# A change to a kernel

A Trainium2 kernel in raw Bass for eight cores. Each change is traced through the code before it is run; then its result is given, and at the end why.

## The inputs

From the reference program:

~~~python
D_MODEL = 1024
BATCH = 8
SEQ = 8192
DEPTH = 1
DEC_BATCH = 32
DEC_SEQ = 2048
PAST_LEN = 128
MIX_WIDTH = D_MODEL
W_A = MIX_WIDTH // 2
W_B = MIX_WIDTH - W_A
HEAD_DIM = 64
N_HEADS_A = W_A // HEAD_DIM
N_HEADS_B = W_B // HEAD_DIM
CONV_A = 3
CONV_B = 31
RMS_EPS = 1e-6
LN_EPS = 1e-5
IN_COLS = 4 * W_A + 3 * W_B
SPLITS = (W_A, 2 * W_A, 3 * W_A, 4 * W_A, 4 * W_A + W_B, 4 * W_A + 2 * W_B)
kernel_name = "hybrid_gated_conv_conformer_encoder"
def setup_inputs(seed: int = 0) -> dict:
    key = jax.random.key(seed)
    ks = jax.random.split(key, 16)
    f32 = jnp.float32
    D = D_MODEL
    x_prompt = jax.random.normal(ks[0], (BATCH, SEQ, D), f32)
    x_sample = jax.random.normal(ks[1], (DEC_BATCH, DEC_SEQ, D), f32)
    c_prompt = jax.random.normal(ks[2], (BATCH, D), f32)
    c_sample = jax.random.normal(ks[3], (DEC_BATCH, D), f32)
    norm_g = 1.0 + 0.02 * jax.random.normal(ks[4], (DEPTH, D), f32)
    w_ada = jax.random.normal(ks[5], (DEPTH, D, 3 * D), f32) * (D ** -0.5)
    b_ada = 0.02 * jax.random.normal(ks[6], (DEPTH, 3 * D), f32)
    w_in = jax.random.normal(ks[7], (DEPTH, D, IN_COLS), f32) * (D ** -0.5)
    conv_a_w = jax.random.normal(ks[8], (DEPTH, CONV_A, W_A), f32) * (CONV_A ** -0.5)
    conv_b_w = jax.random.normal(ks[9], (DEPTH, CONV_B, W_B), f32) * (CONV_B ** -0.5)
    conv_b_b = 0.02 * jax.random.normal(ks[10], (DEPTH, W_B), f32)
    ln_g = 1.0 + 0.02 * jax.random.normal(ks[11], (DEPTH, W_B), f32)
    ln_b = 0.02 * jax.random.normal(ks[12], (DEPTH, W_B), f32)
    w_out = jax.random.normal(ks[13], (DEPTH, MIX_WIDTH, D), f32) * (MIX_WIDTH ** -0.5)
    final_g = 1.0 + 0.02 * jax.random.normal(ks[14], (D,), f32)
    return {"x_prompt": x_prompt, "x_sample": x_sample, "c_prompt": c_prompt, "c_sample": c_sample,
            "norm_g": norm_g, "w_ada": w_ada, "b_ada": b_ada, "w_in": w_in,
            "conv_a_w": conv_a_w, "conv_b_w": conv_b_w, "conv_b_b": conv_b_b,
            "ln_g": ln_g, "ln_b": ln_b, "w_out": w_out, "final_g": final_g}
~~~

## The kernel

This version passes the check below. Parts that the changes do not touch are left out, as marked.

~~~python
import contextlib
import numpy as np
import concourse.bass as bass
import concourse.mybir as mybir
from concourse.bass_utils import run_bass_kernel_spmd
F32 = mybir.dt.float32
BF16 = mybir.dt.bfloat16
AF = mybir.ActivationFunctionType
ALU = mybir.AluOpType
D = 1024
NT = 512
WA_ = 512
INC = 3584
KB = 31
KA = 3
RMS_EPS = 1e-6
LN_EPS = 1e-5
N_CORES = 8
SEQ_TILES = (16, 4, 4, 4, 4)
PH = 8
MT = 1024
SH = 5
class Tracker:
    ENGINES = ("tensor", "vector", "scalar", "gpsimd", "sync")
    def __init__(self, nc, stack):
        self.nc = nc
        self.stack = stack
        self.sems = {}
        self.count = {}
        self.streams = {e: [] for e in self.ENGINES}
        self.waited = {e: {} for e in self.ENGINES}
        self.lastw = {}
        self.readers = {}
        self.pending = {e: [] for e in self.ENGINES}
        self.nsem = 0
        self.clock = 0
        self.touch = {}
        for e in ("tensor", "vector", "scalar", "gpsimd"):
            self._sem(e)
    def _sem(self, key):
        if key not in self.sems:
            self.nsem += 1
            self.sems[key] = self.stack.enter_context(self.nc.semaphore("sm%d" % self.nsem))
# ... lines 44 to 67 left out
    def _touch(self, reads, writes):
# ... lines 69 to 71 left out
        for b in writes:
            self.touch[b] = self.clock
    def op(self, eng, fn, reads=(), writes=(), signal=True):
        self._touch(reads, writes)
        self._need(eng, self._deps(eng, reads, writes))
        self.pending[eng].append((tuple(reads), tuple(writes)))
        if signal:
            self.count[eng] += 1
            v = self.count[eng]
            sem = self.sems[eng]
            self.streams[eng].append(lambda e, fn=fn, sem=sem: fn(e).then_inc(sem, 1))
            ev = (eng, v)
            for rs, ws in self.pending[eng]:
                for b in rs:
                    self.readers.setdefault(b, []).append(ev)
                for b in ws:
                    self.lastw[b] = ev
                    self.readers[b] = []
            self.pending[eng] = []
        else:
            self.streams[eng].append(lambda e, fn=fn: fn(e))
    def dma(self, eng, fn, reads=(), writes=(), semkey=None):
        self._touch(reads, writes)
        self._sem(semkey)
        self._need(eng, self._deps(eng, reads, writes))
        self.count[semkey] += 16
        v = self.count[semkey]
        sem = self.sems[semkey]
        self.streams[eng].append(lambda e, fn=fn, sem=sem: fn(e).then_inc(sem, 16))
        ev = (semkey, v)
        for b in reads:
            self.readers.setdefault(b, []).append(ev)
        for b in writes:
            self.lastw[b] = ev
            self.readers[b] = []
        return ev
# ... lines 108 to 117 left out
class Ring:
    def __init__(self, name, bufs, tracker):
        self.name, self.bufs, self.t = name, bufs, tracker
        self.pinned = set()
    def next(self, pin=False):
        cands = [j for j in range(len(self.bufs)) if j not in self.pinned]
        j = min(cands, key=lambda j: self.t.touch.get((self.name, j), -1 + 0.001 * j))
        self.t.clock += 1
        self.t.touch[(self.name, j)] = self.t.clock
        if pin:
            self.pinned.add(j)
        return self.bufs[j], (self.name, j)
    def unpin(self, key):
        self.pinned.discard(key[1])
def build_nc(seq_tiles=SEQ_TILES):
# ... lines 133 to 135 left out
    mac_seq, mac_first, mac_last, mac_halo = [], [], [], []
    nb = 0
# ... lines 138 to 147 left out
    HC = 16 * nb
    nc = bass.Bass("TRN2", target_bir_lowering=False)
    x_d = nc.dram_tensor("x", [ntiles * NT, D], F32, kind="ExternalInput").ap()
    cT_d = nc.dram_tensor("cT", [D, nseq], F32, kind="ExternalInput").ap()
    ng_d = nc.dram_tensor("ngT", [128, 8], F32, kind="ExternalInput").ap()
    wada_d = nc.dram_tensor("w_ada", [D, 3 * D], F32, kind="ExternalInput").ap()
    badaT_d = nc.dram_tensor("b_adaT", [128, 24], F32, kind="ExternalInput").ap()
    bgate_d = nc.dram_tensor("b_gate", [nseq, D], F32, kind="ExternalInput").ap()
    win_d = nc.dram_tensor("w_in", [D, INC], F32, kind="ExternalInput").ap()
    ca_d = nc.dram_tensor("caT", [128, 4 * KA], F32, kind="ExternalInput").ap()
    wt_d = nc.dram_tensor("wtap", [128, 32 * SH * PH], F32, kind="ExternalInput").ap()
    cbb_d = nc.dram_tensor("cbb", [1, 512], F32, kind="ExternalInput").ap()
    lng_d = nc.dram_tensor("lngT", [128, 4], F32, kind="ExternalInput").ap()
    lnb_d = nc.dram_tensor("lnbT", [128, 4], F32, kind="ExternalInput").ap()
    wout_d = nc.dram_tensor("w_out", [D, D], F32, kind="ExternalInput").ap()
    fg_d = nc.dram_tensor("fg", [1, D], F32, kind="ExternalInput").ap()
    y_d = nc.dram_tensor("y", [ntiles * NT, D], F32, kind="ExternalOutput").ap()
    gate_d = nc.dram_tensor("gate_scratch", [nseq, D], F32).ap()
    u_d = nc.dram_tensor("u_scratch", [2, 512, PH, 128], BF16).ap()
    uh_d = nc.dram_tensor("uh_scratch", [512, PH, 2 * max(nb, 1)], BF16).ap()
    wg_d = nc.dram_tensor("wg_scratch", [max(nseq - 1, 1), 128, 8 * D], BF16).ap()
    wc_d = nc.dram_tensor("wc_scratch", [8, 128, 4 * SH * 128], BF16).ap()
    x_v = x_d.rearrange("(m n r) d -> m r n d", n=128, r=PH)
    y_v = y_d.rearrange("(m n r) d -> m r n d", n=128, r=PH)
    with contextlib.ExitStack() as st:
        def sb(name, shape, dt):
            return st.enter_context(nc.sbuf_tensor(name, shape, dt))
        def ps(name, shape, dt):
            return st.enter_context(nc.psum_tensor(name, shape, dt))
        T = Tracker(nc, st)
        w_in_sb = sb("w_in_sb", [128, 8, INC], BF16)
        w_out_sb = sb("w_out_sb", [128, 8, D], BF16)
        WC = Ring("wc", [sb("wc%d" % i, [128, 4 * SH * 128], BF16) for i in range(2)], T)
        V = sb("V", [128, 32, 132], BF16)
        VH = sb("VH", [128, 32, 2 * max(nb, 1)], BF16)
        u_sb = sb("u_sb", [128, 4, NT], BF16)
        t1 = sb("t1", [128, 4, 2, 6, 128], BF16)
        t1L = sb("t1L", [128, 4, 1], BF16)
        t1H = sb("t1H", [128, 4, max(nb, 1)], BF16)
        ga = sb("ga", [128, 4, PH, 128], BF16)
        gb = sb("gb", [128, 4, PH, 128], BF16)
        XN = Ring("xn", [sb("xn%d" % i, [128, PH, 128], BF16) for i in range(2)], T)
        BR = Ring("br", [sb("br%d" % i, [128, PH, 128], BF16) for i in range(2)], T)
        SQ = Ring("sq", [sb("sq%d" % i, [128, NT], BF16) for i in range(2)], T)
        cbb_bc = sb("cbb_bc", [128, 512], F32)
        mask = sb("mask", [128, 16], F32)
# ... lines 194 to 212 left out
        LS = Ring("ls", [sb("ls%d" % i, [128, 4, PH], F32) for i in range(4)], T)
        XB = Ring("xb", [sb("xb%d" % i, [128, D + 1], F32) for i in range(6)], T)
        TPT = [sb("tp%d" % i, [128, NT + 2], F32) for i in range(5)]
        TP = Ring("tp", [t[:, 0:NT] for t in TPT], T)
        WS = Ring("ws", [sb("ws%d" % i, [128, 256], F32) for i in range(3)], T)
        PB = Ring("pb", [ps("pb%d" % i, [128, NT], F32) for i in range(8)], T)
# ... lines 219 to 224 left out
        def small_load(t, d, key):
            T.dma("sync", lambda e: e.dma_start(out=t[:], in_=d), writes=[key], semkey=("ld", key))
# ... lines 227 to 236 left out
                                                 base=0, pattern=[[-8, 16]], channel_multiplier=1), reads=["mask"], writes=["mask"])
        T.op("gpsimd", lambda e: e.affine_select(out=mask[:], in_=mask[:], compare_op=ALU.is_ge, fill=0.0,
                                                 base=7, pattern=[[8, 16]], channel_multiplier=-1), reads=["mask"], writes=["mask"])
        T.op("vector", lambda e: e.memset(scT[:], 0.0), writes=["scT"])
        T.op("scalar", lambda e: e.activation(out=scT[:, :, 0:nseq], in_=cT_sb[:], func=AF.Silu), reads=["cT", "scT"], writes=["scT"])
        win_order = [(blk, kh) for blk in (5, 4, 0, 2, 3, 1, 6) for kh in range(2)]
        win_st = [(ga[:].rearrange("p j r n -> p (j r n)").bitcast(F32), [("ga", j, q) for j in range(4) for q in range(2)]),
                  (V[:].rearrange("p g c -> p (g c)")[:, 0:4096].bitcast(F32), [("V", j) for j in range(4)] + ["Vl", "Vr"]),
                  (w_out_sb[:].rearrange("p k c -> p (k c)")[:, 0:4096].bitcast(F32), [("w_out", kc, c) for kc in range(4) for c in range(4)])]
        def win_load(n):
            blk, kh = win_order[n]
            st_, keys = win_st[n % 3]
            T.dma("sync", lambda e: e.dma_start(out=st_.rearrange("p (k c) -> p k c", k=4),
                                                in_=win_d[kh * 512:(kh + 1) * 512, blk * NT:(blk + 1) * NT].rearrange("(k p) c -> p k c", p=128)),
                  writes=keys, semkey=("wl", n % 3))
        def win_round(n, eng="gpsimd"):
            blk, kh = win_order[n]
            st_, keys = win_st[n % 3]
            T.op(eng, lambda e: e.tensor_copy(out=w_in_sb[:, 4 * kh:4 * kh + 4, blk * NT:(blk + 1) * NT], in_=st_.rearrange("p (k c) -> p k c", k=4)),
                 reads=keys, writes=[("w_in", blk, kh)])
# ... lines 257 to 335 left out
        def turn_tile(i):
            hT, s = hTb[i % 2], mac_seq[i // 2]
            for kc in range(8):
# ... lines 339 to 342 left out
                T.op("vector", lambda e, pt=pt, kc=kc: e.tensor_scalar(out=hT[:, kc, :], in0=pt[:, 0:NT], scalar1=gsT[:, kc, s:s + 1],
                                                                       scalar2=shT[:, kc, s:s + 1], op0=ALU.mult, op1=ALU.add),
                     reads=[pkey, "gsT", "shT"], writes=[("hT", i % 2, kc)])
        def mod_load(kc, third, pin=False, after=()):
            xbuf, xkey = XB.next(pin=pin)
            T.dma("sync", lambda e: e.dma_start(out=xbuf[:, 0:D], in_=wada_d[kc * 128:(kc + 1) * 128, third * D:(third + 1) * D]),
# ... lines 349 to 400 left out
            T.op("vector", lambda e, kc=kc: e.tensor_scalar(out=hTb[0][:, kc, :], in0=hTb[0][:, kc, :], scalar1=gsT[:, kc, 0:1],
                                                            scalar2=shT[:, kc, 0:1], op0=ALU.mult, op1=ALU.add),
                 reads=[("hT", 0, kc), "gsT", "shT"], writes=[("hT", 0, kc)])
        wtap = gb[:].rearrange("p j r n -> p (j r n)").bitcast(F32)[:, 0:32 * SH * PH]
        gbkeys = [("gb", j, q) for j in range(4) for q in range(2)]
        for n in range(5):
            win_round(n)
# ... lines 408 to 412 left out
        def hTh(k):
            return t1[:, k // 2, 1, 0:3, :].rearrange("p r n -> p (r n)")[:, 192 * (k % 2):192 * (k % 2) + HC]
# ... lines 415 to 430 left out
        def halo_turn():
            for k2 in range(8):
                pb, pkey = PB.next()
                pt = pb[:].bitcast(BF16)
                for n, (c0, nrow, xbuf, xkey, xnf, xnkey, keys) in enumerate(hal):
                    pe_transpose(xnf[0:nrow, k2 * 128:(k2 + 1) * 128], xnkey, nrow, pt, pkey, 16 * c0, n == len(hal) - 1)
                T.op("scalar", lambda e, pt=pt, k2=k2: e.activation(out=hTh(k2), in_=pt[:, 0:HC], func=AF.Copy),
                     reads=[pkey], writes=[("hh", k2)] + Vkeys)
            for c0, nrow, xbuf, xkey, xnf, xnkey, keys in hal:
                XN.unpin(xnkey)
            segs = {}
            for m, b in enumerate(mac_halo):
                if b is not None:
                    lo, hi = segs.get(mac_seq[m], (16 * b, 16 * b))
                    segs[mac_seq[m]] = (min(lo, 16 * b), max(hi, 16 * b + 16))
            hkeys = [("hh", kc) for kc in range(8)]
            for mt_, op in ((gsT, ALU.mult), (shT, ALU.add)):
                for s, (lo, hi) in segs.items():
                    hv = t1[:, :, 1, 0:3, :].rearrange("p j r n -> p j (r n)").rearrange("p j (k c) -> p j k c", k=2)[:, :, :, lo:hi]
                    T.op("gpsimd", lambda e, mt_=mt_, op=op, s=s, lo=lo, hi=hi, hv=hv: e.tensor_tensor(
                        out=hv, in0=hv, in1=mt_[:, :, s:s + 1].rearrange("p (j k) s -> p j k s", j=4).to_broadcast([128, 4, 2, hi - lo]), op=op),
                        reads=hkeys + ["gsT", "shT"], writes=hkeys + Vkeys)
        NWC = 4 * SH * 128
        wc_stage = [(w[:], [("wc", n)]) for n, w in enumerate(WC.bufs)]
        wflat = w_out_sb[:].rearrange("p k c -> p (k c)")
        for n in (2, 0, 1):
            wc_stage.append((wflat[:, n * NWC:(n + 1) * NWC], [("w_out", kc, c) for kc in range(8) for c in range(4)
                                                              if n * NWC < kc * D + c * 256 + 256 and kc * D + c * 256 < (n + 1) * NWC]))
        wc_slot = {}
        wt2 = []
        def taps_keep():
            wt2.extend(TP.next(pin=True))
            T.op("vector", lambda e: e.tensor_copy(out=wt2[0][:, 0:480], in_=wtap[:, 800:1280]), reads=gbkeys, writes=[wt2[1]])
        def taps(h):
            return wtap[:, h * 160:(h + 1) * 160] if h < 5 else wt2[0][:, (h - 5) * 160:(h - 4) * 160]
        def wc_build(h, eng):
            w, keys = wc_stage[h] if h < 5 else wc_stage[h - 5]
            T.op(eng, lambda e: e.tensor_tensor(
                out=w.rearrange("p (a c) -> p a c", c=16), in0=taps(h).unsqueeze(2).to_broadcast([128, 160, 16]),
                in1=mask[:].unsqueeze(1).to_broadcast([128, 160, 16]), op=ALU.mult), reads=(gbkeys if h < 5 else [wt2[1]]) + ["mask"], writes=keys)
            wc_slot[h] = (w, keys, None)
        def wc_store(h):
            w, keys = wc_stage[h] if h < 5 else wc_stage[h - 5]
            T.dma("sync", lambda e: e.dma_start(out=wc_d[h], in_=w), reads=keys, writes=[("wcd", h)], semkey=("wcs", h))
        def wc_load(h):
            w, wkey = WC.next(pin=True)
            T.dma("sync", lambda e: e.dma_start(out=w[:], in_=wc_d[h]), reads=[("wcd", h)], writes=[wkey], semkey=("wcl", wkey[1]))
            wc_slot[h] = (w, [wkey], wkey)
        gate_st = {}
        def gate_load(kc, after=()):
            gate_st[kc] = mod_load(kc, 2, pin=True, after=after)
        def gate_piece(kc):
            if kc == 0:
                gate_st["bank"] = PB.next(pin=True)
                gate_st["bias"] = TP.next(pin=True)
                bb, bk = gate_st["bias"]
                for q in range(4):
                    T.dma("sync", lambda e, q=q: e.dma_start(out=bb[32 * q:32 * q + nseq, 0:256], in_=bgate_d[:, q * 256:(q + 1) * 256]),
                          writes=[(bk, q)] + ([bk] if q == 0 else []), semkey=("gb", q))
            bank, bkey = gate_st["bank"]
            xbuf, xkey = gate_st[kc]
            for q in range(4):
                T.op("tensor", lambda e, q=q: e.matmul(
                    bank[32 * q:32 * q + 32, 0:256], lhsT=scT[:, kc, :], rhs=xbuf[:, q * 256:(q + 1) * 256],
                    start=(kc == 0), stop=(kc == 7), tile_position=(0, 32 * q)),
                    reads=["scT", xkey], writes=[bkey], signal=(q == 3))
            XB.unpin(xkey)
            if kc == 7:
                bb, bk = gate_st["bias"]
                for q in range(4):
                    T.op("vector", lambda e, q=q: e.tensor_tensor(out=bb[32 * q:32 * q + nseq, 0:256], in0=bank[32 * q:32 * q + nseq, 0:256],
                                                                  in1=bb[32 * q:32 * q + nseq, 0:256], op=ALU.add),
                         reads=[bkey, bk, (bk, q)], writes=[(bk, q)])
                    T.dma("sync", lambda e, q=q: e.dma_start(out=gate_d[:, q * 256:(q + 1) * 256], in_=bb[32 * q:32 * q + nseq, 0:256]),
                          reads=[bk, (bk, q)], writes=[("gate_d", q)], semkey=("st_gate", q))
                TP.unpin(bk)
                PB.unpin(bkey)
        def load_gate(s):
            T.dma("sync", lambda e: e.dma_start(out=gate_bc[:], in_=gate_d[s:s + 1, :].partition_broadcast(128)),
                  reads=[("gate_d", q) for q in range(4)], writes=["gate_bc"], semkey="ld_gate")
        def mm1(i, col0, n=NT):
            bank, bkey = PB.next()
            blk = col0 // NT
# ... lines 514 to 526 left out
            return bank, bkey
        def act_to(t, tkey, bank, bkey, func, scale=1.0, n=NT):
            T.op("scalar", lambda e: e.activation(out=t[:, 0:n], in_=bank[:, 0:n], func=func, scale=scale), reads=[bkey], writes=[tkey])
        def u_mul(j, t, tkey, bank, bkey):
            T.op("vector", lambda e: e.scalar_tensor_tensor(out=u_sb[:, j, :], in0=t[:], scalar=1.0, in1=bank[:], op0=ALU.add, op1=ALU.mult),
                 reads=[tkey, bkey], writes=[("u", j)])
        def t1_mul(i, j, t, tkey, bank, bkey):
            q = i % 2
            T.op("vector", lambda e: e.tensor_tensor(out=t1[:, j, q, 1:5, :].rearrange("p r n -> p (r n)"), in0=bank[:], in1=t[:], op=ALU.mult),
                 reads=[tkey, bkey], writes=[("t1", j, q)])
        ready = set()
        def gated_rows(grp, m, q, j):
            if m == nmac - 1 and q == 1:
                return hTb[0][:, 4 * grp + j, :], ("hT", 0, 4 * grp + j)
            return (gb if grp else ga)[:, j, 4 * q:4 * q + 4, :].rearrange("p r n -> p (r n)"), ("gb" if grp else "ga", j, q)
        def ga_mul(i, j, t, tkey, bank, bkey):
            q = i % 2
            gv, gkey = gated_rows(0, i // 2, q, j)
            T.op("vector", lambda e: e.tensor_tensor(out=gv, in0=bank[:], in1=t[:], op=ALU.mult), reads=[tkey, bkey], writes=[gkey])
        KIND = {"glu": (5, 4, AF.Tanh, 0.5), "a1": (0, 2, AF.Copy, 1.0), "a2": (3, 1, AF.Silu, 1.0)}
        def second(kind, i, j, t, tkey, bank, bkey):
            if kind == "glu":
                u_mul(j, t, tkey, bank, bkey)
            elif kind == "a1":
                t1_mul(i, j, t, tkey, bank, bkey)
            else:
                ga_mul(i, j, t, tkey, bank, bkey)
# ... lines 554 to 564 left out
        def pair(kind, i, j):
            pair_half(kind, i, j, 0)
            pair_half(kind, i, j, 1)
        def pair_all(kind, i, mid=None):
            ba, bb_, func, scale = KIND[kind]
            held = []
# ... lines 571 to 582 left out
        def halo_pair(kind, j):
            ba, bb_, func, scale = KIND[kind]
            if True:
                bank, bkey = mm1(None, ba * NT + j * 128, HC)
                t, tkey = TP.next()
                act_to(t, tkey, bank, bkey, func, scale, HC)
                bank2, bkey2 = mm1(None, bb_ * NT + j * 128, HC)
                if kind == "glu":
                    uh, uhkey = halo_u
                    T.op("vector", lambda e, j=j, t=t, bank2=bank2: e.scalar_tensor_tensor(
                        out=uh[:, j * HC:(j + 1) * HC].rearrange("p (s n) -> p n s", s=PH), in0=t[:, 0:HC].rearrange("p (n s) -> p n s", s=PH),
                        scalar=1.0, in1=bank2[:, 0:HC].rearrange("p (n s) -> p n s", s=PH), op0=ALU.add, op1=ALU.mult),
                        reads=[tkey, bkey2], writes=[(uhkey, j)] + ([uhkey] if j == 0 else []))
                    T.dma("sync", lambda e, j=j: e.dma_start(out=uh_d[j * 128:(j + 1) * 128],
                                                             in_=uh[:, j * HC:(j + 1) * HC].rearrange("p (s n) -> p s n", s=PH)),
                          reads=[uhkey, (uhkey, j)], writes=[("uhd", j)], semkey=("uh", j))
                else:
                    T.op("vector", lambda e, j=j, t=t, bank2=bank2: e.tensor_tensor(
                        out=t1H[:, j, :], in0=bank2[:, 0:HC].rearrange("p (b t) -> p b t", t=16)[:, :, 0],
                        in1=t[:, 0:HC].rearrange("p (b t) -> p b t", t=16)[:, :, 0], op=ALU.mult),
                        reads=[tkey, bkey2], writes=["t1H"])
        def halo_back():
            for j in range(4):
                T.dma("sync", lambda e, j=j: e.dma_start(out=VH[:, 8 * j:8 * j + 8, :],
                                                         in_=uh_d[j * 128:(j + 1) * 128].rearrange("(g c) s n -> (c s) g n", c=16)),
                      reads=[("uhd", j)], writes=[("VH", j)], semkey=("vh", j))
        def u_store(i, j):
            m, q = divmod(i, 2)
            T.dma("sync", lambda e: e.dma_start(out=u_d[m % 2, j * 128:(j + 1) * 128, 4 * q:4 * q + 4, :],
                                                in_=u_sb[:, j, :].rearrange("p (s n) -> p s n", s=4)),
                  reads=[("u", j)], writes=[("ud", m % 2, q, j)], semkey=("us", q, j))
        def v_left(m):
            if mac_first[m]:
                T.op("gpsimd", lambda e: e.memset(V[:, :, 0:2], 0.0), writes=["Vl"])
            else:
                T.op("gpsimd", lambda e: e.tensor_copy(out=V[:, :, 0:2], in_=V[:, :, 128:130]), reads=[("V", j) for j in range(4)], writes=["Vl"])
        def v_right(m):
            b = mac_halo[m]
            if b is None:
                T.op("gpsimd", lambda e: e.memset(V[:, :, 130:132], 0.0), writes=["Vr"])
            else:
                T.op("gpsimd", lambda e: e.tensor_copy(out=V[:, :, 130:132], in_=VH[:, :, 2 * b:2 * b + 2]), reads=[("VH", j) for j in range(4)], writes=["Vr"])
        def v_load(m, j):
            T.dma("sync", lambda e: e.dma_start(out=V[:, 8 * j:8 * j + 8, 2:130],
                                                in_=u_d[m % 2, j * 128:(j + 1) * 128].rearrange("(g c) s n -> (c s) g n", c=16)),
                  reads=[("ud", m % 2, 0, j), ("ud", m % 2, 1, j)], writes=[("V", j)], semkey=("vl", j))
        lnq = []
        def spare(ring):
            return len(ring.bufs) - len(ring.pinned)
# ... lines 632 to 639 left out
        def conv(m, h):
            j = h // 2
            bank, bkey = PB.next(pin=True)
            w, wkeys, wkey = wc_slot.pop(h)
            for g in range(4):
                for k in range(SH):
                    T.op("tensor", lambda e, g=g, k=k: e.matmul(
                        bank[:, g * 128:(g + 1) * 128], lhsT=V[:, 4 * h + g, k:k + 128], rhs=w[:, (g * SH + k) * 128:(g * SH + k + 1) * 128],
                        start=(k == 0), stop=(k == SH - 1)),
                        reads=wkeys + [("V", j), "Vl", "Vr"], writes=[bkey], signal=(g == 3 and k == SH - 1))
            if wkey is not None:
                WC.unpin(wkey)
            ob = []
# ... lines 653 to 656 left out
            sqb = []
            def o3():
                return ob[0].rearrange("p (r c) -> p r c", r=PH)
            cb = cbb_bc[:, h * 64:(h + 1) * 64].rearrange("p (g c) -> p g c", g=4).unsqueeze(1).to_broadcast([128, PH, 4, 16])
            def bc(k):
                return ls[:, k, :].unsqueeze(2).to_broadcast([128, PH, 64])
            def evac():
                if spare(TP) < 2:
                    return False
                ob.extend(TP.next(pin=True))
                o4 = ob[0].rearrange("p (r g c) -> p r g c", r=PH, g=4)
                T.op("vector", lambda e: e.tensor_tensor(out=o4, in0=bank[:].rearrange("p (g r c) -> p r g c", g=4, r=PH), in1=cb, op=ALU.add),
                     reads=[bkey, "cbb"], writes=[ob[1]])
                PB.unpin(bkey)
            def mean():
                T.op("vector", lambda e: e.reduce_sum(out=ls[:, 0, :], in_=o3(), axis=mybir.AxisListType.X), reads=[ob[1]], writes=[lskey])
# ... lines 673 to 711 left out
                    def f():
                        if (m, q, j) not in zdone or spare(TP) < 2:
                            return False
                        br, brkey = got
                        tts[q] = TP.next(pin=True)
                        tt, ttkey = tts[q]
                        T.op("scalar", lambda e: e.activation(out=tt, in_=br[:, 4 * q:4 * q + 4, :].rearrange("p r n -> p (r n)"), func=AF.Silu,
                                                              scale=lng[:, j:j + 1], bias=lnb[:, j:j + 1]),
                             reads=[brkey, "lng", "lnb"], writes=[ttkey])
                        if q == 1:
                            BR.unpin(brkey)
                        return None
                    return f
                def gated(q):
                    def f():
                        tt, ttkey = tts[q]
                        gv, gkey = gated_rows(1, m, q, j)
                        T.op("vector", lambda e: e.tensor_tensor(out=gv, in0=gv, in1=tt, op=ALU.mult),
                             reads=[ttkey, gkey], writes=[gkey])
                        ready.add((1, m, q, j))
                        TP.unpin(ttkey)
                        return None
# ... lines 734 to 762 left out
        def conv_a(m, q, j, eng="vector"):
# ... lines 764 to 766 left out
            def tap0():
# ... lines 768 to 771 left out
                T.op(eng, lambda e: e.tensor_scalar(out=acc, in0=tv[:, 0:NT], scalar1=caT[:, j * KA:j * KA + 1], scalar2=None, op0=ALU.mult),
                     reads=tr, writes=[akey])
            def tap(k):
                acc, akey = box
                T.op(eng, lambda e, k=k: e.scalar_tensor_tensor(out=acc, in0=tv[:, k * 128:k * 128 + NT],
# ... lines 777 to 839 left out
        def last_of_seq(m):
            return mac_last[m] and m + 1 < nmac
# ... lines 842 to 850 left out
        CONV = (14, 17, 20, 23, 25, 27, 29, 31)
        PERIOD_1 = list(range(40, 44)) + list(range(8, 16)) + list(range(24, 36))
        CONV_0 = tuple(PERIOD_1[p] for p in (0, 1, 3, 5, 7, 9, 11, 14))
        LAST = (9, 11, 13, 15, 33, 35, 25, 26)
        def period(i, ev, lo=0):
            m, q = divmod(i, 2)
            pm = m - 1
            for f in ev.get(lo - 1, ()):
                f()
            order = list(range(lo, 36))
            if i == 1:
                order = PERIOD_1
            if i == ntiles - 1:
                order = list(range(16)) + list(range(32, 36)) + list(range(24, 32))
            for g in order:
                if g < 8:
                    j, h = divmod(g, 2)
                    pair_half("glu", i, j, h)
                elif g < 16:
                    j, h = divmod(g - 8, 2)
                    pair_half("a1", i, j, h)
                elif g < 24:
                    if pm >= 0:
                        d_group(pm, q, g - 16)
                elif g < 32:
                    j, h = divmod(g - 24, 2)
                    pair_half("a2", i, j, h)
                elif g < 36:
                    zb(i, g - 32)
                else:
                    zb(i - 1, g - 40)
                for f in ev.get(g, ()):
                    f()
        def events(i):
            m, q = divmod(i, 2)
            pm = m - 1
            nxt = i + 1 if i + 1 < ntiles else None
            last = i == ntiles - 1
            ev = {}
            def at(g, f, *a):
                ev.setdefault(g, []).append(lambda: f(*a))
            if q == 1 and i > 1:
                at(-1, v_left, m)
                at(-1, v_right, m)
                at(-1, t1_rows1, m)
            for j in range(4):
                if i > 1:
                    at(2 * j + 1, u_store, i, j)
                    if q == 1:
                        at(2 * j + 5, v_load, m, j)
            if q == 1 and i > 1:
                at(15, t1_rows0, m)
            if q == 1:
                cg = LAST if last else CONV if i > 1 else CONV_0
                if i > 1:
                    at(5, wc_load, 0)
                    at(5, wc_load, 1)
                for n, g in enumerate(cg):
                    at(g, conv, m, n)
                    if n + 2 < 8 and i > 1:
                        at(g, wc_load, n + 2)
            if nxt is not None and i > 1:
                for n in range(6):
                    at(1 + 2 * n, a_next, nxt, n)
                for n in range(8):
                    at(24 + n, h_mod, nxt, n)
            if pm >= 0:
                for sub in range(4):
                    if last:
                        continue
                    at((-1, -1, 9, 11)[sub], d_load, pm, q, sub)
                    at(18 + 2 * sub, d_pow)
                    at(20 + 2 * sub, d_finish)
                    at(22 + 2 * sub, y_store)
                if q == 1 and last_of_seq(pm) and not last:
                    for k in range(4):
                        at(25 + 2 * k, wg_load, mac_seq[m], k)
                if q == 0:
                    for j in range(4):
                        at(2 * j, conv_a, pm, 0, j)
                        at(25 + 2 * j, conv_a, pm, 1, j)
            if last:
                for j in range(4):
                    at(32 + j, conv_a, m, 0, j)
                    if j < 2:
                        at(25 + 2 * j, conv_a, m, 1, j)
            if i + 2 < ntiles and i > 0:
                for sub in range(4):
                    at((27, 29, 31, 33)[sub] if pm >= 0 else 32 + sub, a_load, i + 2, (sub,))
            return ev
# ... lines 941 to 962 left out
                wc_build(j, "vector")
        if nb:
            halo_turn()
        for j in range(4):
            v_load(0, j)
        taps_keep()
        wc_build(3, "vector")
        wc_build(4, "vector")
        for n in range(3):
            gate_load(n)
        for j in range(3):
            pair("a2", 0, j)
        if nb:
# ... lines 976 to 981 left out
        T.dma("sync", lambda e: e.dma_start(out=cbb_bc[:], in_=cbb_d.partition_broadcast(128)), writes=["cbb"], semkey="ld_cbb")
        T.dma("sync", lambda e: e.dma_start(out=fg_bc[:], in_=fg_d.partition_broadcast(128)), writes=["fg_bc"], semkey="ld_fg")
        if nb:
            for j in range(4):
                halo_pair("a1", j)
        gate_piece(0)
        gate_load(6)
        BR.unpin(halo_u[1])
        v_left(0)
        v_right(0)
        pair("a2", 0, 3)
        gate_piece(1)
        gate_load(7)
        ev = events(1)
        def at(g, f, *a):
            ev.setdefault(g, []).insert(0, lambda: f(*a))
        P = PERIOD_1
# ... lines 999 to 1074 left out
    m.update(shared)
    return m
def _wtap(w):
    out = np.zeros((16, PH, 32, SH, PH), np.float32)
    wg = w.reshape(KB, 32, 16)
    for s in range(PH):
        for m in range(SH):
            for r in range(PH):
                tap = PH * (m - 2) + s - r + 15
                if 0 <= tap < KB:
                    out[:, s, :, m, r] = wg[tap].T
    return np.ascontiguousarray(out.reshape(128, 32 * SH * PH))
def _shared(norm_g, w_ada, b_ada, w_in, conv_a_w, conv_b_w, conv_b_b, ln_g, ln_b, w_out, final_g):
    f = lambda a: np.ascontiguousarray(np.asarray(a, dtype=np.float32))
    return {
        "ngT": f(np.asarray(norm_g)[0].reshape(8, 128).T),
        "w_ada": f(np.asarray(w_ada)[0]),
        "b_adaT": f(np.asarray(b_ada)[0].reshape(24, 128).T),
        "b_gate": f(np.asarray(b_ada)[0][2 * D:].reshape(1, D).repeat(5, axis=0)),
        "w_in": f(np.asarray(w_in)[0]),
        "caT": f(np.asarray(conv_a_w)[0].reshape(KA, 4, 128).transpose(2, 1, 0).reshape(128, 4 * KA)),
        "wtap": _wtap(np.asarray(conv_b_w, dtype=np.float32)[0]),
        "cbb": f(np.asarray(conv_b_b)[0].reshape(1, 512)),
        "lngT": f(np.asarray(ln_g)[0].reshape(4, 128).T),
        "lnbT": f(np.asarray(ln_b)[0].reshape(4, 128).T),
        "w_out": f(np.asarray(w_out)[0]),
        "fg": f(np.asarray(final_g).reshape(1, D)),
    }
# ... lines 1103 to 1120 left out
~~~

## The check

Each version is built for the chip and then run in the instruction-level simulator with its race detector on. The run must end, and the outputs must be finite and agree with the reference within bounds. A version can fail by a data race, a semaphore race, a deadlock, NaN or inf, wrong values, a read of memory that it has not written, or a refusal by the build. The simulator fills memory that was never written with NaN and refuses most reads of bytes that still belong to an earlier tile.

## Change 1, to the kernel above

~~~diff
--- before.py
+++ after.py
@@ -19,7 +19,9 @@
 SEQ_TILES = (16, 4, 4, 4, 4)
 PH = 8
 MT = 1024
-SH = 5
+SH = 3
+NTP = 8 * SH * PH
+NWC = 8 * NTP
 class Tracker:
     ENGINES = ("tensor", "vector", "scalar", "gpsimd", "sync")
     def __init__(self, nc, stack):
@@ -155,7 +157,7 @@
     bgate_d = nc.dram_tensor("b_gate", [nseq, D], F32, kind="ExternalInput").ap()
     win_d = nc.dram_tensor("w_in", [D, INC], F32, kind="ExternalInput").ap()
     ca_d = nc.dram_tensor("caT", [128, 4 * KA], F32, kind="ExternalInput").ap()
-    wt_d = nc.dram_tensor("wtap", [128, 32 * SH * PH], F32, kind="ExternalInput").ap()
+    wt_d = nc.dram_tensor("wtap", [128, 8 * NTP], F32, kind="ExternalInput").ap()
     cbb_d = nc.dram_tensor("cbb", [1, 512], F32, kind="ExternalInput").ap()
     lng_d = nc.dram_tensor("lngT", [128, 4], F32, kind="ExternalInput").ap()
     lnb_d = nc.dram_tensor("lnbT", [128, 4], F32, kind="ExternalInput").ap()
@@ -166,7 +168,7 @@
     u_d = nc.dram_tensor("u_scratch", [2, 512, PH, 128], BF16).ap()
     uh_d = nc.dram_tensor("uh_scratch", [512, PH, 2 * max(nb, 1)], BF16).ap()
     wg_d = nc.dram_tensor("wg_scratch", [max(nseq - 1, 1), 128, 8 * D], BF16).ap()
-    wc_d = nc.dram_tensor("wc_scratch", [8, 128, 4 * SH * 128], BF16).ap()
+    wc_d = nc.dram_tensor("wc_scratch", [8, 128, NWC], BF16).ap()
     x_v = x_d.rearrange("(m n r) d -> m r n d", n=128, r=PH)
     y_v = y_d.rearrange("(m n r) d -> m r n d", n=128, r=PH)
     with contextlib.ExitStack() as st:
@@ -177,10 +179,11 @@
         T = Tracker(nc, st)
         w_in_sb = sb("w_in_sb", [128, 8, INC], BF16)
         w_out_sb = sb("w_out_sb", [128, 8, D], BF16)
-        WC = Ring("wc", [sb("wc%d" % i, [128, 4 * SH * 128], BF16) for i in range(2)], T)
-        V = sb("V", [128, 32, 132], BF16)
-        VH = sb("VH", [128, 32, 2 * max(nb, 1)], BF16)
-        u_sb = sb("u_sb", [128, 4, NT], BF16)
+        WC = Ring("wc", [sb("wc%d" % i, [128, NWC], BF16) for i in range(2)], T)
+        V = sb("V", [128, 48, 132], BF16)
+        VL = sb("VL", [128, 64, 2], BF16)
+        VH = sb("VH", [128, 64, 2 * max(nb, 1)], BF16)
+        u_sb = sb("u_sb", [128, 2, NT], BF16)
         t1 = sb("t1", [128, 4, 2, 6, 128], BF16)
         t1L = sb("t1L", [128, 4, 1], BF16)
         t1H = sb("t1H", [128, 4, max(nb, 1)], BF16)
@@ -237,11 +240,12 @@
                                                  base=0, pattern=[[-8, 16]], channel_multiplier=1), reads=["mask"], writes=["mask"])
         T.op("gpsimd", lambda e: e.affine_select(out=mask[:], in_=mask[:], compare_op=ALU.is_ge, fill=0.0,
                                                  base=7, pattern=[[8, 16]], channel_multiplier=-1), reads=["mask"], writes=["mask"])
+        T.op("vector", lambda e: e.tensor_tensor(out=mask[:, 0:8], in0=mask[:, 0:8], in1=mask[:, 8:16], op=ALU.add), reads=["mask"], writes=["mask"])
         T.op("vector", lambda e: e.memset(scT[:], 0.0), writes=["scT"])
         T.op("scalar", lambda e: e.activation(out=scT[:, :, 0:nseq], in_=cT_sb[:], func=AF.Silu), reads=["cT", "scT"], writes=["scT"])
         win_order = [(blk, kh) for blk in (5, 4, 0, 2, 3, 1, 6) for kh in range(2)]
         win_st = [(ga[:].rearrange("p j r n -> p (j r n)").bitcast(F32), [("ga", j, q) for j in range(4) for q in range(2)]),
-                  (V[:].rearrange("p g c -> p (g c)")[:, 0:4096].bitcast(F32), [("V", j) for j in range(4)] + ["Vl", "Vr"]),
+                  (V[:].rearrange("p g c -> p (g c)")[:, 0:4096].bitcast(F32), [(k, n) + hf for n in range(3) for k, hf in (("V", (0,)), ("V", (1,)), ("Vl", ()), ("Vr", ()))]),
                   (w_out_sb[:].rearrange("p k c -> p (k c)")[:, 0:4096].bitcast(F32), [("w_out", kc, c) for kc in range(4) for c in range(4)])]
         def win_load(n):
             blk, kh = win_order[n]
@@ -401,7 +405,7 @@
             T.op("vector", lambda e, kc=kc: e.tensor_scalar(out=hTb[0][:, kc, :], in0=hTb[0][:, kc, :], scalar1=gsT[:, kc, 0:1],
                                                             scalar2=shT[:, kc, 0:1], op0=ALU.mult, op1=ALU.add),
                  reads=[("hT", 0, kc), "gsT", "shT"], writes=[("hT", 0, kc)])
-        wtap = gb[:].rearrange("p j r n -> p (j r n)").bitcast(F32)[:, 0:32 * SH * PH]
+        wtap = gb[:].rearrange("p j r n -> p (j r n)").bitcast(F32)[:, 0:8 * NTP]
         gbkeys = [("gb", j, q) for j in range(4) for q in range(2)]
         for n in range(5):
             win_round(n)
@@ -450,27 +454,27 @@
                     T.op("gpsimd", lambda e, mt_=mt_, op=op, s=s, lo=lo, hi=hi, hv=hv: e.tensor_tensor(
                         out=hv, in0=hv, in1=mt_[:, :, s:s + 1].rearrange("p (j k) s -> p j k s", j=4).to_broadcast([128, 4, 2, hi - lo]), op=op),
                         reads=hkeys + ["gsT", "shT"], writes=hkeys + Vkeys)
-        NWC = 4 * SH * 128
         wc_stage = [(w[:], [("wc", n)]) for n, w in enumerate(WC.bufs)]
         wflat = w_out_sb[:].rearrange("p k c -> p (k c)")
-        for n in (2, 0, 1):
+        for n in (3, 4, 2, 0, 1):
             wc_stage.append((wflat[:, n * NWC:(n + 1) * NWC], [("w_out", kc, c) for kc in range(8) for c in range(4)
                                                               if n * NWC < kc * D + c * 256 + 256 and kc * D + c * 256 < (n + 1) * NWC]))
         wc_slot = {}
         wt2 = []
         def taps_keep():
-            wt2.extend(TP.next(pin=True))
-            T.op("vector", lambda e: e.tensor_copy(out=wt2[0][:, 0:480], in_=wtap[:, 800:1280]), reads=gbkeys, writes=[wt2[1]])
+            t, tkey = TP.next(pin=True)
+            wt2.extend((TPT[tkey[1]][:].bitcast(BF16), tkey))
+            T.op("vector", lambda e: e.tensor_copy(out=wt2[0][:, 0:4 * NTP], in_=wtap[:, 4 * NTP:8 * NTP]), reads=gbkeys, writes=[wt2[1]])
         def taps(h):
-            return wtap[:, h * 160:(h + 1) * 160] if h < 5 else wt2[0][:, (h - 5) * 160:(h - 4) * 160]
+            return wtap[:, h * NTP:(h + 1) * NTP] if h < 4 else wt2[0][:, (h - 4) * NTP:(h - 3) * NTP]
         def wc_build(h, eng):
-            w, keys = wc_stage[h] if h < 5 else wc_stage[h - 5]
+            w, keys = wc_stage[h % 7]
             T.op(eng, lambda e: e.tensor_tensor(
-                out=w.rearrange("p (a c) -> p a c", c=16), in0=taps(h).unsqueeze(2).to_broadcast([128, 160, 16]),
-                in1=mask[:].unsqueeze(1).to_broadcast([128, 160, 16]), op=ALU.mult), reads=(gbkeys if h < 5 else [wt2[1]]) + ["mask"], writes=keys)
+                out=w.rearrange("p (a c) -> p a c", c=8), in0=taps(h).unsqueeze(2).to_broadcast([128, NTP, 8]),
+                in1=mask[:, 0:8].unsqueeze(1).to_broadcast([128, NTP, 8]), op=ALU.mult), reads=(gbkeys if h < 4 else [wt2[1]]) + ["mask"], writes=keys)
             wc_slot[h] = (w, keys, None)
         def wc_store(h):
-            w, keys = wc_stage[h] if h < 5 else wc_stage[h - 5]
+            w, keys = wc_stage[h % 7]
             T.dma("sync", lambda e: e.dma_start(out=wc_d[h], in_=w), reads=keys, writes=[("wcd", h)], semkey=("wcs", h))
         def wc_load(h):
             w, wkey = WC.next(pin=True)
@@ -527,9 +531,14 @@
             return bank, bkey
         def act_to(t, tkey, bank, bkey, func, scale=1.0, n=NT):
             T.op("scalar", lambda e: e.activation(out=t[:, 0:n], in_=bank[:, 0:n], func=func, scale=scale), reads=[bkey], writes=[tkey])
-        def u_mul(j, t, tkey, bank, bkey):
-            T.op("vector", lambda e: e.scalar_tensor_tensor(out=u_sb[:, j, :], in0=t[:], scalar=1.0, in1=bank[:], op0=ALU.add, op1=ALU.mult),
-                 reads=[tkey, bkey], writes=[("u", j)])
+        def u_buf(i, j):
+            if i < 2 and j >= 2:
+                return SQ.bufs[j - 2][:], ("sq", j - 2)
+            return u_sb[:, j % 2, :], ("u", j % 2)
+        def u_mul(i, j, t, tkey, bank, bkey):
+            u, ukey = u_buf(i, j)
+            T.op("vector", lambda e: e.scalar_tensor_tensor(out=u, in0=t[:], scalar=1.0, in1=bank[:], op0=ALU.add, op1=ALU.mult),
+                 reads=[tkey, bkey], writes=[ukey])
         def t1_mul(i, j, t, tkey, bank, bkey):
             q = i % 2
             T.op("vector", lambda e: e.tensor_tensor(out=t1[:, j, q, 1:5, :].rearrange("p r n -> p (r n)"), in0=bank[:], in1=t[:], op=ALU.mult),
@@ -546,7 +555,7 @@
         KIND = {"glu": (5, 4, AF.Tanh, 0.5), "a1": (0, 2, AF.Copy, 1.0), "a2": (3, 1, AF.Silu, 1.0)}
         def second(kind, i, j, t, tkey, bank, bkey):
             if kind == "glu":
-                u_mul(j, t, tkey, bank, bkey)
+                u_mul(i, j, t, tkey, bank, bkey)
             elif kind == "a1":
                 t1_mul(i, j, t, tkey, bank, bkey)
             else:
@@ -603,29 +612,48 @@
                         reads=[tkey, bkey2], writes=["t1H"])
         def halo_back():
             for j in range(4):
-                T.dma("sync", lambda e, j=j: e.dma_start(out=VH[:, 8 * j:8 * j + 8, :],
-                                                         in_=uh_d[j * 128:(j + 1) * 128].rearrange("(g c) s n -> (c s) g n", c=16)),
+                T.dma("sync", lambda e, j=j: e.dma_start(out=VH[0:64, 16 * j:16 * j + 16, :],
+                                                         in_=uh_d[j * 128:(j + 1) * 128].rearrange("(g c) s n -> (c s) g n", c=8)),
                       reads=[("uhd", j)], writes=[("VH", j)], semkey=("vh", j))
+        def halo_copy():
+            T.dma("sync", lambda e: e.dma_start(out=VH[64:128], in_=VH[0:64]), reads=[("VH", j) for j in range(4)], writes=["VH1"], semkey="vh1")
         def u_store(i, j):
             m, q = divmod(i, 2)
+            u, ukey = u_buf(i, j)
             T.dma("sync", lambda e: e.dma_start(out=u_d[m % 2, j * 128:(j + 1) * 128, 4 * q:4 * q + 4, :],
-                                                in_=u_sb[:, j, :].rearrange("p (s n) -> p s n", s=4)),
-                  reads=[("u", j)], writes=[("ud", m % 2, q, j)], semkey=("us", q, j))
-        def v_left(m):
+                                                in_=u.rearrange("p (s n) -> p s n", s=4)),
+                  reads=[ukey], writes=[("ud", m % 2, q, j)], semkey=("us", q, j))
+        def vs(m, j):
+            n = (4 * m + j) % 3
+            return n, V[:, 16 * n:16 * n + 16, :]
+        def v_left(m, j):
+            n, v = vs(m, j)
             if mac_first[m]:
-                T.op("gpsimd", lambda e: e.memset(V[:, :, 0:2], 0.0), writes=["Vl"])
+                T.op("gpsimd", lambda e: e.memset(v[:, :, 0:2], 0.0), writes=[("Vl", n)])
             else:
-                T.op("gpsimd", lambda e: e.tensor_copy(out=V[:, :, 0:2], in_=V[:, :, 128:130]), reads=[("V", j) for j in range(4)], writes=["Vl"])
-        def v_right(m):
+                T.op("gpsimd", lambda e: e.tensor_copy(out=v[:, :, 0:2], in_=VL[:, 16 * j:16 * j + 16, :]), reads=[("VL", j)], writes=[("Vl", n)])
+        def v_right(m, j):
+            n, v = vs(m, j)
             b = mac_halo[m]
-            if b is None:
-                T.op("gpsimd", lambda e: e.memset(V[:, :, 130:132], 0.0), writes=["Vr"])
-            else:
-                T.op("gpsimd", lambda e: e.tensor_copy(out=V[:, :, 130:132], in_=VH[:, :, 2 * b:2 * b + 2]), reads=[("VH", j) for j in range(4)], writes=["Vr"])
+            for hf in range(2):
+                p, c = slice(64 * hf, 64 * hf + 64), slice(130 - hf, 132 - hf)
+                if b is None:
+                    T.op("vector", lambda e, p=p, c=c: e.memset(v[p, :, c], 0.0), writes=[("Vr", n)])
+                else:
+                    T.op("vector", lambda e, p=p, c=c: e.tensor_copy(out=v[p, :, c], in_=VH[p, 16 * j:16 * j + 16, 2 * b:2 * b + 2]),
+                         reads=["VH1" if hf else ("VH", j)], writes=[("Vr", n)])
         def v_load(m, j):
-            T.dma("sync", lambda e: e.dma_start(out=V[:, 8 * j:8 * j + 8, 2:130],
-                                                in_=u_d[m % 2, j * 128:(j + 1) * 128].rearrange("(g c) s n -> (c s) g n", c=16)),
-                  reads=[("ud", m % 2, 0, j), ("ud", m % 2, 1, j)], writes=[("V", j)], semkey=("vl", j))
+            n, v = vs(m, j)
+            for hf in range(2):
+                T.dma("sync", lambda e, hf=hf: e.dma_start(out=v[64 * hf:64 * hf + 64, :, 2 - hf:130 - hf],
+                                                           in_=u_d[m % 2, j * 128:(j + 1) * 128].rearrange("(g c) s n -> (c s) g n", c=8)),
+                      reads=[("ud", m % 2, 0, j), ("ud", m % 2, 1, j), ("Vl", n)], writes=[("V", n, hf)],
+                      semkey=("vl", n, hf))
+        def v_keep(m, j):
+            if not mac_last[m]:
+                n, v = vs(m, j)
+                T.op("gpsimd", lambda e: e.tensor_copy(out=VL[:, 16 * j:16 * j + 16, :], in_=v[:, :, 128:130]),
+                     reads=[("V", n, 0), ("V", n, 1), ("Vr", n)], writes=[("VL", j)])
         lnq = []
         def spare(ring):
             return len(ring.bufs) - len(ring.pinned)
@@ -641,12 +669,13 @@
             j = h // 2
             bank, bkey = PB.next(pin=True)
             w, wkeys, wkey = wc_slot.pop(h)
-            for g in range(4):
-                for k in range(SH):
-                    T.op("tensor", lambda e, g=g, k=k: e.matmul(
-                        bank[:, g * 128:(g + 1) * 128], lhsT=V[:, 4 * h + g, k:k + 128], rhs=w[:, (g * SH + k) * 128:(g * SH + k + 1) * 128],
+            n, v = vs(m, j)
+            for g in range(8):
+                for k, off in enumerate((0, 2, 3)):
+                    T.op("tensor", lambda e, g=g, k=k, off=off: e.matmul(
+                        bank[:, g * 64:(g + 1) * 64], lhsT=v[:, 8 * (h % 2) + g, off:off + 128], rhs=w[:, (g * SH + k) * 64:(g * SH + k + 1) * 64],
                         start=(k == 0), stop=(k == SH - 1)),
-                        reads=wkeys + [("V", j), "Vl", "Vr"], writes=[bkey], signal=(g == 3 and k == SH - 1))
+                        reads=wkeys + [("V", n, 0), ("V", n, 1), ("Vl", n), ("Vr", n)], writes=[bkey], signal=(g == 7 and k == SH - 1))
             if wkey is not None:
                 WC.unpin(wkey)
             ob = []
@@ -657,15 +686,15 @@
             sqb = []
             def o3():
                 return ob[0].rearrange("p (r c) -> p r c", r=PH)
-            cb = cbb_bc[:, h * 64:(h + 1) * 64].rearrange("p (g c) -> p g c", g=4).unsqueeze(1).to_broadcast([128, PH, 4, 16])
+            cb = cbb_bc[:, h * 64:(h + 1) * 64].rearrange("p (g c) -> p g c", g=8).unsqueeze(1).to_broadcast([128, PH, 8, 8])
             def bc(k):
                 return ls[:, k, :].unsqueeze(2).to_broadcast([128, PH, 64])
             def evac():
                 if spare(TP) < 2:
                     return False
                 ob.extend(TP.next(pin=True))
-                o4 = ob[0].rearrange("p (r g c) -> p r g c", r=PH, g=4)
-                T.op("vector", lambda e: e.tensor_tensor(out=o4, in0=bank[:].rearrange("p (g r c) -> p r g c", g=4, r=PH), in1=cb, op=ALU.add),
+                o4 = ob[0].rearrange("p (r g c) -> p r g c", r=PH, g=8)
+                T.op("vector", lambda e: e.tensor_tensor(out=o4, in0=bank[:].rearrange("p (g r c) -> p r g c", g=8, r=PH), in1=cb, op=ALU.add),
                      reads=[bkey, "cbb"], writes=[ob[1]])
                 PB.unpin(bkey)
             def mean():
@@ -890,13 +919,14 @@
             def at(g, f, *a):
                 ev.setdefault(g, []).append(lambda: f(*a))
             if q == 1 and i > 1:
-                at(-1, v_left, m)
-                at(-1, v_right, m)
+                for j in range(3):
+                    at(-1, v_left, m, j)
+                    at(-1, v_right, m, j)
                 at(-1, t1_rows1, m)
             for j in range(4):
                 if i > 1:
                     at(2 * j + 1, u_store, i, j)
-                    if q == 1:
+                    if q == 1 and j < 3:
                         at(2 * j + 5, v_load, m, j)
             if q == 1 and i > 1:
                 at(15, t1_rows0, m)
@@ -907,8 +937,14 @@
                     at(5, wc_load, 1)
                 for n, g in enumerate(cg):
                     at(g, conv, m, n)
+                    if n % 2 == 0:
+                        at(g, v_keep, m, n // 2)
                     if n + 2 < 8 and i > 1:
                         at(g, wc_load, n + 2)
+                    if n == 1:
+                        at(g, v_left, m, 3)
+                        at(g, v_right, m, 3)
+                        at(g, v_load, m, 3)
             if nxt is not None and i > 1:
                 for n in range(6):
                     at(1 + 2 * n, a_next, nxt, n)
@@ -963,7 +999,8 @@
                 wc_build(j, "vector")
         if nb:
             halo_turn()
-        for j in range(4):
+        for j in range(3):
+            v_left(0, j)
             v_load(0, j)
         taps_keep()
         wc_build(3, "vector")
@@ -982,13 +1019,14 @@
         T.dma("sync", lambda e: e.dma_start(out=cbb_bc[:], in_=cbb_d.partition_broadcast(128)), writes=["cbb"], semkey="ld_cbb")
         T.dma("sync", lambda e: e.dma_start(out=fg_bc[:], in_=fg_d.partition_broadcast(128)), writes=["fg_bc"], semkey="ld_fg")
         if nb:
+            halo_copy()
             for j in range(4):
                 halo_pair("a1", j)
         gate_piece(0)
         gate_load(6)
         BR.unpin(halo_u[1])
-        v_left(0)
-        v_right(0)
+        for j in range(3):
+            v_right(0, j)
         pair("a2", 0, 3)
         gate_piece(1)
         gate_load(7)
@@ -1075,15 +1113,16 @@
     m.update(shared)
     return m
 def _wtap(w):
-    out = np.zeros((16, PH, 32, SH, PH), np.float32)
-    wg = w.reshape(KB, 32, 16)
-    for s in range(PH):
-        for m in range(SH):
-            for r in range(PH):
-                tap = PH * (m - 2) + s - r + 15
-                if 0 <= tap < KB:
-                    out[:, s, :, m, r] = wg[tap].T
-    return np.ascontiguousarray(out.reshape(128, 32 * SH * PH))
+    out = np.zeros((2, 8, PH, 64, SH, PH), np.float32)
+    wg = w.reshape(KB, 64, 8)
+    for hf, shifts in enumerate(((0, 2, None), (1, 3, 4))):
+        for m, k in enumerate(shifts):
+            for s in range(PH):
+                for r in range(PH):
+                    tap = -1 if k is None else PH * (k - 2) + s - r + 15
+                    if 0 <= tap < KB:
+                        out[hf, :, s, :, m, r] = wg[tap].T
+    return np.ascontiguousarray(out.reshape(128, 8 * NTP))
 def _shared(norm_g, w_ada, b_ada, w_in, conv_a_w, conv_b_w, conv_b_b, ln_g, ln_b, w_out, final_g):
     f = lambda a: np.ascontiguousarray(np.asarray(a, dtype=np.float32))
     return {
~~~

### Trace

1. Hunks in order.
- `SH = 3`, `NTP` = 8·3·8 = 192, `NWC` = 1536.
- `wt_d` [128, 1536] and `wc_d` [8, 128, 1536].
- SBUF: `wc` 1536 wide, `V` [128,48,132] (three slots), new `VL`, `VH` [128,64,2nb], `u_sb` two slots.
- New vector add folds `mask[:, 8:16]` into `mask[:, 0:8]`.
- `win_st` gets keys `("V",n,hf)`, `("Vl",n)`, `("Vr",n)`.
- `wtap` 1536 wide; five `w_out_sb` stages; `wt2` a bf16 view of `TPT`; `wc_stage[h % 7]`.
- `u_buf` borrows `SQ.bufs` for i<2, j≥2.
- `halo_back`, `halo_copy`, `vs`, `v_left`, `v_right`, `v_load`, `v_keep`: two partition halves, shifted by one column.
- `conv`: 8 groups × offsets (0,2,3), 64 columns each; `cb` and `o4` use g=8.
- `events` and the prologue: per-slot `v_left`/`v_right`/`v_load`, `v_keep`, `halo_copy`.
- `_wtap` re-laid for two halves.

2. Space, bytes per partition. `wc`: 2·5120 → 2·3072, −4096. `V`: 8448 → 12672, +4224. `VL`: +256. `u_sb`: 4096 → 2048, −2048. `VH`: nb counts halo boundaries, 7+4·1 = 11 if every non-last macro tile has one, so 1408 → 2816, +1408. Net −256. The total cannot be formed from the printed lines, but it does not grow. `wt2` needs 768 bf16 of 1028; stage 4 ends at 7680 ≤ 8192; `wtap` takes 1536 of 2048 fp32.

3. Arithmetic. Half 0 holds block n at column n+2, half 1 at column n+1. Output block n at offset 0 reads block n−2 (half 0) and n−1 (half 1): shifts 0 and 1. Offset 2 reads n and n+1: shifts 2 and 3. Offset 3 reads n+1 (weight zero, `None`) and n+2: shift 4. This equals `((0, 2, None), (1, 3, 4))`. The mask selects c = p//8; after the fold partition 64+8c+s selects c, matching `(c s)` in both halves. Weight index (g, k, r, c) gives (g·3+k)·64, as `rhs` slices it. Groups in one bank run one after another: `start` at g+1 clears bits only after group g has finished, and data stays.

4. Columns read per half. Half 0 reads 0..130: left 0:2, load 2:130, right 130:132. Half 1 reads 0..130: column 0 from left, 1:129 load, 129:131 right. `v_keep` copies 128:130: half 0 gets blocks 126, 127; half 1 column 128 holds block 127, which lands in column 0 of the next tile. Every read column has a writer.

5. Overlap of `v_left` and the half-1 load at column 1. `v_left` writes `v[:, :, 0:2]` on all partitions; the hf=1 DMA writes `1:129`. `v_load` lists `("Vl", n)` among its reads, so it waits for `v_left`. The next `v_left` on that slot writes `("Vl", n)`, whose readers include the earlier load DMAs and the `conv` matmuls. Both directions are closed. `v_right` touches 130:132 and 129:131, disjoint from the loads; `v_keep` reads `("Vr", n)` for half-1 column 129.

6. Slot rotation. m=0: slots 0,1,2,0; m=1: 1,2,0,1; m=2: 2,0,1,2. Slot for j=3 equals j=0. It is refilled at n=1, after `conv` h=0, h=1 and `v_keep(m,0)` (n=0) are traced. `u_store(i,3)` at event 7 precedes `CONV[1]`=17 and `LAST[1]`=11. In the last tile `v_load(m,1)` at 7 and `(m,2)` at 9 precede `conv` h=2 at 13. `v_left(m,3)` reads `VL` j=3 at n=1, before `v_keep(m,3)` rewrites it at n=6. For i=1 the n=1 event is `PERIOD_1[1]`=41, which is in the order. The rotation holds.

7. `u_sb` with two slots. For i≥2, `u_mul` j=2 (g=5) writes `("u",0)` after `u_store` j=0 (g=1) read it under that key. For i<2 the stores are in lines left out; `SQ` keys `("sq", 0/1)` match the ring's.

8. `halo_copy` reads `("VH", j)` and writes `"VH1"`; `v_right` hf=1 reads `"VH1"`. The call to `halo_back` is left out (976–981). Partition start 64 with 64 partitions is the same on input and output of the vector copy.

9. First writes to `V` after staging. `win_st[1]` covers bytes of groups 0..30 and part of 31, under the new keys for all three slots. The moved `v_left(0, j)` writes `("Vl", n)`, so it waits for the last `win_round` traced on those keys.

10. `Vkeys`. The printed `halo_turn` writes `[("hh", k2)] + Vkeys` and `hkeys + Vkeys`. Its definition is left out and no hunk touches it. The bytes written there are `t1`, not `V`, so a stale name costs no ordering of `V` bytes by the printed lines. In the passing version those writes stood just before `v_load(0, j)`; any wait the loads drew from them is on `t1` writers, and the loads keep their waits on `("ud", ...)` and the staging keys.

11. Stage index. `wc_stage` has 2+5 = 7 entries: h=0,1 ring buffers; h=2..6 regions 3,4,2,0,1; h=7 → ring buffer 0. Before, h=5,6,7 mapped to entries 0,1,2. Is an early build placed on the `w_in` staging, `w_out_sb` elements 0:4096? h=2 uses 4608:6144 and h=3 uses 6144:7680, both clear. h=4 uses 3072:4608, and its keys include `("w_out",3,c)`, which `win_st[2]` also names; before, h=3 and h=4 used 0:2560 and 2560:5120 at the same place. The trace order is therefore compatible.

12. Lifetimes of h=5,6,7. h=7 overwrites ring buffer 0 under `("wc",0)`, read by `conv` h=0 and `wc_store(0)`; formerly h=5 took that buffer, so it is free by then if builds go in order. h=5 and h=6 now sit in `w_out_sb` 0:3072, where only h=3 and h=4 sat before (h=7 at 5120:7680). If the left-out schedule (999–1074) fills `w_out_sb` low rows after `conv` h=4 but before h=5 or 6 is built or consumed, weights would be clobbered. The new order mirrors the old (top region early, low regions late), but the old last user of `w_out_sb` was h=7, so a fill after all convolutions of the high rows is implied only for those rows. The deciding lines are not printed.

13. `taps(4)` now reads `wt2`; `taps_keep()` precedes `wc_build(4)`. `wc_build(3)` reads `gbkeys` at the same place. The copy fp32 → bf16 of taps equals the rounding the bf16 `w` applies, as mask is 0 or 0.5, a power of two. The bf16 view reaches bytes 0..1535 of `TPT`, inside the pinned tile. `wg_load` and `wg_mul` are left out.

14. Neighbours. The two `v_right` vector writes share `("Vr", n)` and disjoint partitions; `lastw` takes the later count on the same semaphore, covering the first. Each `v_load` half has its own semaphore `("vl", n, hf)`, one DMA in flight, since the next waits on readers of the slot. Three semaphores are added net (six `vl` against four, plus `vh1`). The mask fold reads and writes `"mask"` after the gpsimd selects. `VH` loads with 64 partitions × 16 groups stay far below the descriptor limit.

15. Weighing. The printed lines show correct taps, full column coverage and keyed ordering. The riskiest new access is column 1 of half 1, written by `v_left` and then the DMA, closed by `("Vl", n)` in the reads of `v_load`. Remaining risk lies in unprinted scheduling around `w_out_sb` stages and `Vkeys`. The forecast is a pass.

Verdict before the run: it passes the check (chance of passing: 66 in 100).

### Result

The version failed with a data race.

~~~text
RaceCondition: Single-core race (core 0)
WRITE(V) without proper synchronization with prior op WRITE(V) which is DVE instruction #68, but this WRITE is only synchronized with DVE instructions through #60. The current op is SDMA packets on HWDGE queue of SP (qSPDynamicHW) engines 0,1,2,3,4,5,6,7,8,9,10,11,12,13,14,15 (#98 on engine 0).
The two writes touch different bytes of one aligned 4-byte SBUF block, which the hardware read-modify-writes as a unit.
Prior Instruction I-16024 : DVE TensorCopy out=[dt.bfloat16@V_set+405633:[[6336, 64], [132, 16], [1, 2]]] in=[dt.bfloat16@VH_set+91168:[[1408, 64], [22, 16], [1, 2]]]  update:S[sm2]++1
Current Instruction I-27177 :  SP DMACopy out=[dt.bfloat16@V_set+405505:[[6336, 64], [132, 16], [1, 128]]] in=[dt.bfloat16@u_scratch_set+393216:[[128, 64], [8192, 16], [1, 128]]] queue=qSPDynamicHW mode=Copy oob_is_err=True cce_op=AluOpType.bypass single_packet=False ant_dge_precooked=False  update:S[sm41]+=16
~~~

## Trying a fix

Two writes hit different bytes of one 4-byte block of `V`. The prior one, at 405633 = 64·6336 + 129, is the vector copy in `v_right` for `hf=1`, columns 129:131 of slot 0; its `VH` offset gives j=3 and b=0. The current DMA starts at 405505, column 1, and writes 1:129. Its source 393216 = 384·1024 is j=3. Columns 128 and 129 share a word, so step 5's "disjoint" fails. At `n == 1` the change traces `v_right`, then `v_load`, whose keys name `("Vl", n)` but not `("Vr", n)`; the u rows are older, so they carry no newer vector wait. The prologue traces the load first, also unkeyed. A repair can order both directions: if `v_right` reads `("V", n, hf)`, it waits for an earlier load and a later load waits for it. The memset branch has the same slip.

~~~diff
--- before.py
+++ after.py
@@ -639,8 +639,8 @@
                 p, c = slice(64 * hf, 64 * hf + 64), slice(130 - hf, 132 - hf)
                 if b is None:
-                    T.op("vector", lambda e, p=p, c=c: e.memset(v[p, :, c], 0.0), writes=[("Vr", n)])
+                    T.op("vector", lambda e, p=p, c=c: e.memset(v[p, :, c], 0.0), reads=[("V", n, hf)], writes=[("Vr", n)])
                 else:
                     T.op("vector", lambda e, p=p, c=c: e.tensor_copy(out=v[p, :, c], in_=VH[p, 16 * j:16 * j + 16, 2 * b:2 * b + 2]),
-                         reads=["VH1" if hf else ("VH", j)], writes=[("Vr", n)])
+                         reads=["VH1" if hf else ("VH", j), ("V", n, hf)], writes=[("Vr", n)])
         def v_load(m, j):
             n, v = vs(m, j)
~~~

With `("V", n, hf)` read by `v_right`, the load that follows waits on that reader's vector count, and the prologue's `v_right` waits for its load. Column 1 is already closed by `("Vl", n)`; half 0 ends on a word boundary. Waits point only at operations traced earlier, so no cycle arises, and no space or semaphore is added. The remaining risk is a second fault in the left-out stage schedule or `Vkeys`. A pass is more likely. Chance of passing: 79 in 100.

The patched version passed the check.

The pass confirms the race at columns 128 and 129 and the key that closes it; the patched version was not run on a chip. The patch cures the fault, since load and copy now wait in either trace order. It gives up their overlap, for `hf=0` too, where no word is shared. The memset branch and `hf=0` were not tested alone. The cause's "the u rows are older" rests on left-out stores for i<2, a guess stated as fact.

## Why change 1 failed

Disjoint elements are not enough: by the message, an engine's write and a DMA's write to different bytes of one aligned 4-byte SBUF block, as here, need ordering, because the block is read and written back as a unit.

Before the change the writers met at columns 2 and 130. Both are even, and so is the row of 132, so each word had one writer and the loads needed no key against `"Vl"` or `"Vr"`.

The Trainium skill's "DMA: Bandwidth & Descriptors" says that SDMA does read-modify-writes below 512 B, and these runs are 256 B. Its "SBUF — State Buffer" reports exact bytes for bf16 accesses 2 bytes past a 4-byte boundary. Whether the two writers would lose data on a chip was not tried.

The trace in hindsight. Step 5 went wrong: "`v_right` touches 130:132 and 129:131, disjoint from the loads". It took disjoint elements as needing no order and never turned columns into bytes. In a row of `V`, column 128 is bytes 256–257 and column 129 is bytes 258–259.

The lines `at(g, v_right, m, 3)` and `at(g, v_load, m, 3)` stand back to back on different engines. Step 6 visited that event and checked the slot rotation, the `u` stores and the reuse of `VL`, but not the word that the two writes share. Step 14 compared the two `v_right` writes only with each other.

Step 15's "keyed ordering" is therefore false, and it ranked the left edge as riskiest while the right edge was open. Step 12's doubt about the `w_out_sb` stages did not decide the case: the patched version passed with those stages as the change left them.

To carry over. When two writers of an SBUF tile with elements narrower than 4 bytes meet at a boundary, as at an odd column here, convert both ranges to bytes. If they share an aligned 4-byte word and one is an engine's write and the other a DMA's, as here, check that a dependency orders the two writes, whichever of them is traced first.
